# A change to a kernel

A Trainium2 kernel in raw Bass for eight cores. Each change is traced through the code before it is run; then its result is given, and at the end why.

## The inputs

From the reference program:

~~~python
D_MODEL = 1024
BATCH = 8
SEQ = 2048
DEPTH = 2
GRID_W = 64
CTX_LEN = 256
RET_HEADS = 4
RET_DIM = 64
RET_W = RET_HEADS * RET_DIM
RET_CHUNK = 128
MLA_HEADS = 8
MLA_NOPE = 64
MLA_ROPE = 32
MLA_V = 64
MLA_Q_RANK = 256
MLA_KV_RANK = 128
MLA_W = MLA_HEADS * MLA_V
POOL_GROUPS = 4
POOL_WINDOWS = (2, 4, 8, 16)
POOL_W = D_MODEL - RET_W - MLA_W
POOL_GDIM = POOL_W // POOL_GROUPS
MIX_W = RET_W + MLA_W + POOL_W
IN_SIZES = (RET_W, RET_W, RET_W, RET_W, MLA_Q_RANK, MLA_KV_RANK, MLA_ROPE, POOL_W)
IN_W = sum(IN_SIZES)
D_FF = 4 * D_MODEL
Q_BLOCK = 128
ROPE_BASE = 10000.0
EPS = 1e-6
def setup_inputs(seed: int = 0) -> dict:
    key = jax.random.key(seed)
    ks = jax.random.split(key, 20)
    f32 = jnp.float32
    def nrm(k, shape, fan_in):
        return jax.random.normal(k, shape, f32) * (fan_in ** -0.5)
    def gain(k, shape):
        return 1.0 + 0.02 * jax.random.normal(k, shape, f32)
    base = 1.0 - 2.0 ** (-5.0 - jnp.arange(RET_HEADS, dtype=f32))
    logit = jnp.log(base) - jnp.log1p(-base)
    ret_decay_logit = jnp.broadcast_to(logit, (DEPTH, 2, RET_HEADS)) + 0.1 * jax.random.normal(ks[12], (DEPTH, 2, RET_HEADS), f32)
    return {
        "x": jax.random.normal(ks[0], (BATCH, SEQ, D_MODEL), f32),
        "c": jax.random.normal(ks[1], (BATCH, D_MODEL), f32),
        "ctx": jax.random.normal(ks[2], (BATCH, CTX_LEN, D_MODEL), f32),
        "c_ctx": jax.random.normal(ks[3], (D_MODEL,), f32),
        "w_ada": nrm(ks[4], (DEPTH, D_MODEL, 6 * D_MODEL), D_MODEL),
        "b_ada": 0.01 * jax.random.normal(ks[5], (DEPTH, 6 * D_MODEL), f32),
        "norm_mix": gain(ks[6], (DEPTH, D_MODEL)),
        "w_in": nrm(ks[7], (DEPTH, D_MODEL, IN_W), D_MODEL),
        "q_norm": gain(ks[8], (DEPTH, MLA_Q_RANK)),
        "w_uq": nrm(ks[9], (DEPTH, MLA_Q_RANK, MLA_HEADS * (MLA_NOPE + MLA_ROPE)), MLA_Q_RANK),
        "kv_norm": gain(ks[10], (DEPTH, MLA_KV_RANK)),
        "w_ukv": nrm(ks[11], (DEPTH, MLA_KV_RANK, MLA_HEADS * (MLA_NOPE + MLA_V)), MLA_KV_RANK),
        "ret_decay_logit": ret_decay_logit,
        "w_pool": nrm(ks[13], (DEPTH, POOL_GROUPS, POOL_GDIM, POOL_GDIM), POOL_GDIM),
        "pool_scale": 1.0 + 0.1 * jax.random.normal(ks[14], (DEPTH, POOL_W), f32),
        "w_out": nrm(ks[15], (DEPTH, MIX_W, D_MODEL), MIX_W),
        "norm_mlp": gain(ks[16], (DEPTH, D_MODEL)),
        "w_ff1": nrm(ks[17], (DEPTH, D_MODEL, D_FF), D_MODEL),
        "w_ff2": nrm(ks[18], (DEPTH, D_FF, D_MODEL), D_FF),
        "norm_final": gain(ks[19], (D_MODEL,)),
    }
~~~

## The kernel

This version passes the check below. Parts that the changes do not touch are left out, as marked.

~~~python
import numpy as np
from contextlib import ExitStack
import concourse.bass as bass
import concourse.mybir as mybir
from concourse.bass_utils import run_bass_kernel_spmd
F32 = mybir.dt.float32
BF16 = mybir.dt.bfloat16
ALU = mybir.AluOpType
AF = mybir.ActivationFunctionType
AX = mybir.AxisListType
D = 1024
T = 2304
NT = 18
BLK = [(0, 256), (256, 512), (768, 512), (1280, 512), (1792, 512)]
EPS = 1e-6
SCALE_MLA = 96.0 ** -0.5
B_ORDER = [1, 0] + list(range(17, 1, -1))
# ... lines 18 to 21 left out
    def at(self, *key):
        return (self.sem, 0) if Sig.counting else (self.sem, self.n[key])
    def tick(self, *key):
        if Sig.counting:
            assert key not in self.n, key
            self.total += self.step
            self.n[key] = self.total
        else:
            self.told += self.step
            assert self.n[key] == self.told, (key, self.n[key], self.told)
        return self.sem, self.step
class Counting:
    def wait_ge(self, *a, **k):
        return self
# ... lines 36 to 55 left out
def qblocks(l):
    return [0, 1, 2, 3, 4] if l == 0 else [1, 2, 3, 4]
# ... lines 58 to 62 left out
    order = qorder(l)
# ... lines 64 to 69 left out
    for qi, bi in enumerate(order):
# ... lines 71 to 88 left out
def build_nc():
# ... lines 90 to 112 left out
    def bank(b, p0, p1, c0, c1):
        if b < 4:
            o = 512 * (b % 2)
            return ps2[b // 2][p0:p1, o + c0:o + c1]
        if b < 7:
            return ps1[b - 4][p0:p1, c0:c1]
        return psT32[p0:p1, c0:c1]
# ... lines 120 to 122 left out
    H = ar.alloc("H", [128, 8, T], BF16)
# ... lines 124 to 138 left out
    A12 = [ar.alloc("A1", [128, 2, 8, 2], F32), ar.alloc("A2", [128, 2, 8, 2], F32)]
    AF_ = ar.alloc("AFin", [128, 8], F32)
    lg = ar.alloc("lg", [128, 2, 2, 4], F32)
    lg2 = ar.alloc("lg2", [128, 2, 2, 2], F32)
    ones2 = ar.alloc("ones2", [128, 128], BF16)
    small = ar.alloc("small", [128, 64], F32)
    epsb = ar.alloc("epsb", [128, 4], F32)
    base = ar.off
    def own(name, shape, dt, off):
        return ar.alloc(name, shape, dt, off=base + off)
    WqA = own("WqA", [128, 8, 512], BF16, 0)
# ... lines 150 to 152 left out
    kr = own("kr", [128, 2, T], BF16, 16384)
    vbt = own("vbt", [128, NT, 256], BF16, 25600)
    Sbf = own("Sbf", [128, NT, 2, 2, 64], BF16, 34816)
    t1f = [own("t1f", [128, 512], F32, 44032 + 2048 * i) for i in range(2)]
    t2f = [own("t2f", [128, 512], F32, 48128 + 2048 * i) for i in range(2)]
# ... lines 158 to 160 left out
    Sf = [own("Sf", [128, 2, 64], F32, 52480 + 512 * i) for i in range(4)]
    Wv = own("Wv", [128, 8, 256], BF16, 54528)
    SD = [own("SD", [128, 2, 2, 2, 128], BF16, 54528 + 2048 * i) for i in range(2)]
    rope = [own("rope", [128, 2, 512], F32, 58624 + 4096 * i) for i in range(2)]
    kt = own("kt", [128, 4, 256], BF16, 66816)
    vw = [own("vw", [128, 512], BF16, 68864 + 1024 * i) for i in range(4)]
    mconst = own("mconst", [128, 4, 128], F32, 72960)
    efree = own("efree", [128, 2, 128], F32, 75008)
    mtmp = own("mtmp", [128, 2, 128], F32, 76032)
    WkA = own("WkA", [128, 8, 512], BF16, 79872)
    Ust = own("Ust", [128, NT, 2, 64], F32, 88064)
    Wvf = own("Wvf", [128, 8, 256], F32, 88064)
    qr = [own("qr", [128, 2, 512], BF16, 66816 + 2048 * i) for i in range(2)]
    qd = [own("qd", [128, 2, 512], BF16, 70912 + 2048 * i) for i in range(2)]
    sqr = own("sqr", [128, 2, 512], BF16, 75008)
    gs = own("gs", [128, 2, 512], F32, 77056)
    l1 = own("l1", [128, 2, 512], F32, 81152)
# ... lines 178 to 184 stand in the diff
    Wu = own("Wu", [128, 8, 256], BF16, 0)
    Wout_p = own("Wout_p", [128, 2, 1024], BF16, 4096)
# ... lines 187 to 213 left out
    vaug = ar.alloc("vaug", [128, NT, 4, 192], BF16)
    qTh = [ar.alloc("qTh", [128, 512], BF16) for _ in range(QRING)]
    PT = [ar.alloc("PT", [128, 1024], BF16) for _ in range(3)]
    mixm = [ar.alloc("mixm", [128, 4, 512], BF16) for _ in range(2)]
# ... lines 218 to 224 stand in the diff
    wada1 = own("wada", [128, 8, 1024], BF16, 79872)
    ost = [own("ost", [128, 512], F32, 79872 + 2048 * i) for i in range(4)]
    stack = ExitStack()
    def sig(name, step=1):
        return Sig(stack.enter_context(nc.semaphore(name)), step)
    x_in = [sig("x_in%d" % b, 16) for b in range(5)]
    const_in = sig("const_in", 16)
    wada_in = [sig("wada_in%d" % i, 16) for i in range(2)]
    wk_in, wq_in, wg_in, woutr_in = sig("wk_in", 16), sig("wq_in", 16), sig("wg_in", 16), sig("woutr_in", 16)
# ... lines 234 to 236 left out
    ang_in = [sig("angles_in%d" % i, 16) for i in range(2)]
    wuq_in, wukv_in, woutm_in = sig("wuq_in", 16), sig("wukv_in", 16), sig("woutm_in", 16)
    w1_in = [sig("w1_in%d" % i, 16) for i in range(3)]
    w2_in = [sig("w2_in%d" % i, 16) for i in range(3)]
    out_done = [sig("out_done%d" % i, 16) for i in range(4)]
    consts_set = sig("consts_set")
# ... lines 243 to 249 stand in the diff
    pl_pe, pl_act, pl_dve = sig("pool_pe"), sig("pool_act"), sig("pool_dve")
    mp_pe, mp_act, mp_dve = sig("mlaproj_pe"), sig("mlaproj_act"), sig("mlaproj_dve")
    kv_pe, kv_act, kv_dve = sig("kv_pe"), sig("kv_act"), sig("kv_dve")
    s_done, p_done, pv_done, side_pe = sig("s_done"), sig("p_done"), sig("pv_done"), sig("side_pe")
    at_dve, ones_set = sig("att_dve"), sig("ones_set")
# ... lines 255 to 257 left out
    ost_done = sig("ost_done")
# ... lines 259 to 266 left out
    def mod(l, vi, c, w):
        return modT[:, l, vi * 8 + c, w:w + 1]
    def xblk(c, bi):
        t0, n = BLK[bi]
        return X[:, c, t0:t0 + n]
# ... lines 272 to 276 left out
        sp.dma_start(out=cst[:, :], in_=cst_d).then_inc(*const_in.tick())
# ... lines 278 to 281 left out
        sp.dma_start(out=Wvf[:, :, :], in_=w_in_d[l].rearrange("(k p) n -> p k n", p=128)[:, :, 512:768]
                     ).then_inc(*wvf_in.tick(l))
    def sp_x(sp, bi):
        t0, n = BLK[bi]
        sp.dma_start(out=X[:, :, t0:t0 + n], in_=xT_d.rearrange("(c p) t -> p c t", p=128)[:, :, t0:t0 + n]
                     ).then_inc(*x_in[bi].tick())
# ... lines 288 to 370 left out
    def tiles_of(bi):
        return [0, 1] if bi == 0 else list(range(4 * bi - 2, 4 * bi + 2))
    def outs(l):
        return [4, 3, 2, 1] + ([0] if l == 0 else [])
# ... lines 375 to 377 left out
    def pool_wk(pool, l):
        wv = w_in_d[l].rearrange("(k p) n -> p k n", p=128)
        if l:
            pool.wait_ge(*ada_mm.at(1, 5))
        pool.dma_start(out=WkA[:, :, 0:256], in_=wv[:, :, 256:512]).then_inc(*wk_in.tick(l, 0))
        pool.dma_start(out=WkA[:, :, 256:512], in_=wv[:, :, 1984:2240]).then_inc(*wk_in.tick(l, 1))
    def pool_wq(pool, l):
        wv = w_in_d[l].rearrange("(k p) n -> p k n", p=128)
        if l:
            pool.wait_ge(*ff2_done.at(0, 6, 4, 7))
        else:
            pool.wait_ge(*h_done.at(0, 0, 4, 7))
        pool.dma_start(out=WqA[:, :, 0:256], in_=wv[:, :, 0:256]).then_inc(*wq_in.tick(l, 0))
# ... lines 391 to 401 stand in the diff
        what, bi = RT_USES[i]
        if i == 2 or i == 3:
            sp.wait_ge(*k_dve.at(l, "t", i - 1, 1))
# ... lines 405 to 411 stand in the diff
        sp.dma_start(out=rope[r][:, :, :], in_=ropeR_d.rearrange("p (a t) -> p a t", a=2)[:, :, (bi - 1) * 512:bi * 512]
                     ).then_inc(*rope_in[r].tick(l, what, bi))
# ... lines 414 to 427 left out
        sp.dma_start(out=mconst[:, :, :], in_=mconst_d.rearrange("p (a i) -> p a i", a=4)).then_inc(*rtab_in.tick(l, 0))
        sp.dma_start(out=efree[:, :, :], in_=efree_d.rearrange("p (a i) -> p a i", a=2)).then_inc(*rtab_in.tick(l, 1))
# ... lines 430 to 439 left out
    def act_ret_mask(act, l, h):
# ... lines 441 to 443 left out
        act.activation(out=mtmp[:, 0, :], in_=mconst[:, 0, :], func=AF.Exp,
                       scale=lg[:, l, 0, h:h + 1]).then_inc(*rt_act.tick(l, "m0", h))
# ... lines 446 to 477 left out
        ts = tiles_of(bi) if bi < 5 else []
        return [ts[0:2], ts[2:4]]
    def pe_states(pe, l):
# ... lines 481 to 520 left out
        for bi in range(5):
# ... lines 522 to 524 left out
                keys(bi + 1)
            if l == 0 and bi < 3:
# ... lines 527 to 533 stand in the diff
                for p in range(2):
# ... lines 535 to 540 stand in the diff
                if half == 0:
                    pe.wait_ge(*k_act.at(l, "kt", bi))
                sums(bi, half)
    def act_states(act, l):
        def values(bi, half):
            if pairs_of(bi)[half]:
                tb = pairs_of(bi)[half][1]
                act.wait_ge(*k_pe.at(l, "v", tb))
                act.activation(out=vbt[:, tb - 1:tb + 1, :],
                               in_=bank(4 + half, 0, 128, 0, 512).rearrange("p (a e) -> p a e", a=2),
                               func=AF.Copy).then_inc(*k_act.tick(l, "v", tb))
# ... lines 552 to 559 left out
        for bi in range(5):
# ... lines 561 to 572 left out
            for half in range(2):
                if bi < 4:
                    values(bi + 1, half)
                if pairs_of(bi)[half]:
# ... lines 577 to 579 left out
                    act.activation(out=Ust[:, tb - 1:tb + 1, :, :], in_=u5[:, :, :, 1, :],
                                   func=AF.Copy).then_inc(*k_act.tick(l, "ub", tb))
# ... lines 582 to 607 stand in the diff
            for p in range(2):
                dve.wait_ge(*k_pe.at(l, "k", bi, p))
                dve_rope(dve, k_dve, l, "k", bi, p, 2 * p, kr[:, p, t0:t0 + n], "kr")
        def values(bi, half):
            for j, tb in enumerate(pairs_of(bi)[half]):
                dve.wait_ge(*k_act.at(l, "v", tb + 1 - j))
# ... lines 614 to 616 left out
                dve.tensor_tensor(out=vw[tb % 4][:, :].rearrange("p (h d e) -> p h d e", h=4, d=2),
                                  in0=bc(pv, 2, [128, 4, 2, 64]), in1=bc(wk2[:, :, :], 3, [128, 4, 2, 64]),
                                  op=ALU.mult).then_inc(*k_dve.tick(l, "vw", tb))
# ... lines 620 to 627 left out
        for bi in range(5):
# ... lines 629 to 635 left out
            for half in range(2):
                for j, tb in enumerate(pairs_of(bi)[half]):
                    if j == 0:
                        dve.wait_ge(*k_act.at(l, "ub", tb + 1))
                    if tb >= 4:
                        dve.wait_ge(*sf_copied.at(l, tb - 4))
                    for p in range(2):
                        c0 = j * 256 + p * 128
                        u = bank(6, 0, 128, c0, c0 + 64)
                        if tb == 0:
                            dve.tensor_copy(out=Sf[0][:, p, :], in_=u).then_inc(*k_dve.tick(l, "sf", tb, p))
                            continue
                        dve.wait_ge(*k_dve.at(l, "sf", tb - 1, p))
                        dve.scalar_tensor_tensor(out=Sf[tb % 4][:, p, :], in0=Sf[(tb - 1) % 4][:, p, :],
                                                 scalar=G2[:, 0, p:p + 1], in1=u, op0=ALU.mult,
# ... lines 651 to 659 stand in the diff
                dve.scalar_tensor_tensor(out=Ust[:, tb, p, :], in0=Ust[:, s, p, :], scalar=G2[:, 1, p:p + 1],
                                         in1=Ust[:, tb, p, :], op0=ALU.mult,
# ... lines 662 to 708 stand in the diff
                        q0, c0 = (h % 2) * 64, (2 * c + h // 2) * 128
                        ins = pe.matmul(bank(sb[h % 2], 0, 128, c0, c0 + 128),
                                        kr[q0:q0 + 64, h // 2, tb * 128:(tb + 1) * 128],
# ... lines 712 to 741 stand in the diff
                    inter = [(d_, s) for d_, s in ((0, tb - 1 if tb else None), (1, slot_b(tb))) if s is not None]
                    for d_, s in inter:
                        ins = pe.matmul(bank(2 + p, q0, q0 + 64, c * 128, c * 128 + 128), Sbf[q0:q0 + 64, s, d_, p, :],
# ... lines 745 to 756 stand in the diff
    def pair(b, n):
        return ps2[b // 2][:, :].rearrange("p (a i) -> p a i", a=2)[:, :, 0:n]
    def act_outs(act, l):
        order = outs(l)
        def gate(i):
            bi = order[i]
            n = BLK[bi][1]
# ... lines 764 to 770 stand in the diff
        for i, bi in enumerate(order):
# ... lines 772 to 785 stand in the diff
        for i in range(4, len(upairs(l))):
# ... lines 787 to 806 stand in the diff
                                            in0=qr[i % 2][:, p, 0:nt * 128].rearrange("p (c i) -> p c i", c=nt),
                                            in1=bc(tabQ[:, d_, p, :], 1, [128, nt, 128]), op=ALU.mult)
            ins.then_inc(*o_dve.tick(l, "qb", bi))
        def gate(i):
            bi = order[i]
            n = BLK[bi][1]
            dve.wait_ge(*o_act.at(l, "l2", bi))
            dve.scalar_tensor_tensor(out=both(l2, n), in0=both(l2, n), scalar=0.5, in1=both(l1, n), op0=ALU.mult,
                                     op1=ALU.add).then_inc(*o_dve.tick(l, "cm", bi))
        def finish(i):
            bi = order[i]
            n = BLK[bi][1]
            dve.wait_ge(*o_act.at(l, "r", bi))
# ... lines 820 to 832 stand in the diff
                    dve.wait_ge(*o_pe.at(l, "o", order[i - 1]))
                for par in range(2):
                    dve.tensor_tensor(out=SD[g][:, par, :, :, :],
# ... lines 836 to 867 stand in the diff
                       ).then_inc(*woutp_in.tick(l))
        pool.wait_ge(*o_pe.at(l, "g", last))
# ... lines 870 to 874 left out
        tb = upairs(l)[i]
# ... lines 876 to 882 left out
    def act_u(act, l, i):
        tb = upairs(l)[i]
        act.wait_ge(*pl_pe.at(l, "u", i))
        act.activation(out=utok[:, tb:tb + 2, :], in_=bank(4 + i % 4, 0, 128, 0, 512).rearrange("p (a e) -> p a e", a=2),
                       func=AF.Copy).then_inc(*pl_act.tick(l, "u", i))
    def pe_pool(pe, l):
        order = qblocks(l)
        nu = len(upairs(l))
        def fold(half):
            for p in range(2):
                for par in range(2):
                    b = 2 * p + par
# ... lines 895 to 903 stand in the diff
        def pooled(i):
            bi = order[i]
            for p in range(2):
# ... lines 907 to 911 left out
                for j, tb in enumerate(tiles_of(bi)):
                    first, last = tb in (0, 2), tb in (1, NT - 1)
# ... lines 914 to 958 left out
        order = qblocks(l)
        for i, bi in enumerate(order):
# ... lines 961 to 971 left out
    def dve_pool(dve, l):
        for half in range(2):
            for p in range(2):
                for par in range(2):
                    b = 2 * p + par
                    dve.wait_ge(*pl_pe.at(l, "fold", half, b))
                    dve.tensor_copy(out=Wc[64 * par:64 * par + 64, p, half * 512:half * 512 + 512],
                                    in_=bank(b, 64 * par, 64 * par + 64, 0, 512)).then_inc(*pl_dve.tick(l, "fold", half, b))
# ... lines 980 to 982 left out
        for bi in qblocks(l):
# ... lines 984 to 986 left out
        if l == 0:
# ... lines 988 to 994 stand in the diff
                       ).then_inc(*wm2_in.tick(l))
    ANGLES = [("p", bi) for bi in range(1, 5)] + [("q", bi) for bi in range(1, 5)]
    def sp_angles(sp, l, what, bi):
        i = ANGLES.index((what, bi))
        if i >= 2:
            was, b0 = ANGLES[i - 2]
            sp.wait_ge(*(mp_dve.at(l, b0, "r2") if was == "p" else at_dve.at(l, "r1", b0, 1)))
        sp.dma_start(out=rq[i % 2][:, :, :], in_=ropeM_d.rearrange("p (a t) -> p a t", a=2)[:, :, (bi - 1) * 512:bi * 512]
                     ).then_inc(*ang_in[i % 2].tick(l, what, bi))
# ... lines 1004 to 1007 left out
        for bi in range(1, 5):
# ... lines 1009 to 1012 left out
        for bi in range(5):
# ... lines 1014 to 1048 left out
        for bi in range(5):
# ... lines 1050 to 1068 left out
        for bi in range(5):
# ... lines 1070 to 1115 left out
        old = qorder(l)[i // 8]
# ... lines 1117 to 1122 left out
        for bi in qorder(l):
# ... lines 1124 to 1145 left out
        for i, (what, j, bi) in enumerate(KV):
# ... lines 1147 to 1158 left out
        for i, (what, j, bi) in enumerate(KV):
# ... lines 1160 to 1171 left out
        for i, (what, j, bi) in enumerate(KV):
# ... lines 1173 to 1199 left out
        order = qorder(l)
# ... lines 1201 to 1292 left out
    def dve_att(dve, l):
        dve_kv(dve, l)
        order = qorder(l)
# ... lines 1296 to 1298 left out
        for st in att_steps(l):
# ... lines 1300 to 1322 left out
            elif st[0] == "qn":
                bi, j = st[1:]
                n = BLK[bi][1]
                b, _ = side.take("qn", bi, j)
# ... lines 1327 to 1332 left out
            elif st[0] == "fin":
# ... lines 1334 to 1338 left out
                dve.reciprocal(out=rden[o0:o0 + 64, 0:n],
                               in_=bank(4 + h % 2, d0, d0 + 64, 0, n)).then_inc(*at_dve.tick(l, "rden", bi, h))
                dve.wait_ge(*at_dve.at(l, "rden", bi, h))
                if qi >= 2 and h == 0:
                    dve.wait_ge(*side_pe.at(l, "w", order[qi - 2], 7))
                dve.tensor_tensor(out=mixm[qi % 2][o0:o0 + 64, h // 2, 0:n], in0=bank(4 + h % 2, o0, o0 + 64, 0, n),
                                  in1=rden[o0:o0 + 64, 0:n], op=ALU.mult).then_inc(*at_dve.tick(l, "mix", bi, h))
            elif st[0] == "w":
                bi, oc = st[1:]
                if bi != order[-1]:
                    b, _ = side.take("x", bi, oc)
# ... lines 1350 to 1355 stand in the diff
    def mlp_jobs(l):
        return [(g, bi) for g in range(8) for bi in qblocks(l)]
# ... lines 1358 to 1360 left out
    def norm_prev(key, back=1):
        i = norm_seq().index(key)
        return norm_seq()[i - back] if i >= back else None
    def ahead(l, k):
        return (l, 1, qblocks(l)[k]) if k < len(qblocks(l)) else None
# ... lines 1366 to 1368 left out
    def pool_mlp(pool, l):
        last = qorder(l)[-1]
        for g in range(8):
            s = g % 3
            if g == 0:
# ... lines 1374 to 1379 stand in the diff
            pool.dma_start(out=W1[s][:, :, :],
                           in_=w_ff1_d[l].rearrange("(k p) n -> p k n", p=128)[:, :, g * 512:(g + 1) * 512]
                           ).then_inc(*w1_in[s].tick(l, g))
            pool.dma_start(out=W2[s][:, :, :],
                           in_=w_ff2_d[l, g * 512:(g + 1) * 512, :].rearrange("(k p) n -> p k n", p=128)
# ... lines 1385 to 1390 stand in the diff
        for k in range(len(jobs) + 1):
            if k < len(jobs):
# ... lines 1393 to 1400 left out
    def norm_bufs(key):
        i = norm_seq().index(key) % 2
        if key[:2] == (0, 0):
            return n_sq, n_rs[i], n_tf, 7
        return m_sq, m_rs[i], m_tf, 0 if key in (ahead(0, 0), ahead(1, 0)) else 7
    def pe_norm_block(pe, key):
        n = BLK[key[2]][1]
        sq, _, _, b = norm_bufs(key)
# ... lines 1409 to 1414 left out
    def act_norm_squares(act, key):
        l, p, bi = key
        t0, n = BLK[bi]
        if norm_prev(key):
            act.wait_ge(*ss_done.at(*norm_prev(key)))
        if p == 1:
            act.wait_ge(*at_dve.at(l, "x", bi, 7))
# ... lines 1422 to 1425 left out
        act.activation(out=norm_bufs(key)[0][:, :, 0:n], in_=X[:, :, t0:t0 + n], func=AF.Square).then_inc(*sq_done.tick(*key))
    def act_norm_root(act, key):
        l, p, bi = key
        n = BLK[bi][1]
# ... lines 1430 to 1450 stand in the diff
        _, rs, tf, _ = norm_bufs(key)
        dve.wait_ge(*rs_done.at(*key))
# ... lines 1453 to 1459 stand in the diff
                    dve.wait_ge(*out_done[c % 4].at(*was))
# ... lines 1461 to 1473 stand in the diff
        u = 0
        last = qorder(l)[-1]
# ... lines 1476 to 1569 left out
    def sp_final(sp):
        bs = qblocks(1)
# ... lines 1572 to 1578 stand in the diff
            sp.wait_ge(*out_done[i].at(bs[-1], 4 + i))
    def pe_program(pe):
# ... lines 1581 to 1618 left out
    def pool_program(pool):
# ... lines 1620 to 1623 left out
        for l in range(2):
# ... lines 1625 to 1635 left out
                pool_ada(pool, 0, 5)
# ... lines 1637 to 1645 stand in the diff
            sp_ret(sp, l)
# ... lines 1647 to 1755 left out
~~~

## The check

Each version is built for the chip and then run in the instruction-level simulator with its race detector on. The run must end, and the outputs must be finite and agree with the reference within bounds. A version can fail by a data race, a semaphore race, a deadlock, NaN or inf, wrong values, a read of memory that it has not written, or a refusal by the build. The simulator fills memory that was never written with NaN and refuses most reads of bytes that still belong to an earlier tile.

## Change 1, to the kernel above

~~~diff
--- before.py
+++ after.py
@@ -178,7 +178,7 @@
     l2 = own("l2", [128, 2, 512], F32, 85248)
     mixr = own("mixr", [128, 2, T], BF16, 89344)
     n_sq = own("sq", [128, 8, 512], BF16, 0)
-    n_tf = [own("tmpf", [128, 512], F32, 8192 + 2048 * i) for i in range(2)]
+    n_tf = [own("tmpf", [128, 512], F32, 8192 + 2048 * i) for i in range(3)]
     n_rs = [own("rs", [128, 512], F32, (77056, 14336)[i]) for i in range(2)]
     wada0 = [own("wada", [128, 8, 1024], BF16, 16384 + 16384 * i) for i in range(2)]
     wadaP = own("wada", [128, 8, 1024], BF16, 67584)
@@ -218,7 +218,7 @@
     W1 = [own("W1", [128, 8, 512], BF16, (0, 34816, 51200)[i]) for i in range(3)]
     W2 = [own("W2", [128, 4, 1024], BF16, (8192, 43008, 59392)[i]) for i in range(3)]
     m_sq = own("sq", [128, 8, 512], BF16, 18432)
-    m_tf = [own("tmpf", [128, 512], F32, 26624 + 2048 * i) for i in range(2)]
+    m_tf = [own("tmpf", [128, 512], F32, (26624, 28672, 16384)[i]) for i in range(3)]
     m_rs = [own("rs", [128, 512], F32, 30720 + 2048 * i) for i in range(2)]
     rl = [own("rl", [128, 512], F32, 67584 + 2048 * i) for i in range(2)]
     h1 = [own("h1", [128, 4, 512], BF16, 71680 + 4096 * i) for i in range(2)]
@@ -243,7 +243,7 @@
     small_act, small_dve = sig("small_act"), sig("small_dve")
     ada_mm, mod_set, a_set = sig("ada_mm"), sig("mod_set"), sig("a_set")
     sq_done, ss_done, ln_done, rs_done = sig("sq_done"), sig("ss_done"), sig("ln_done"), sig("rs_done")
-    tf_done, h_done = sig("tf_done"), sig("h_done")
+    tf_done, h_done = {0: sig("tf_done_dve"), 1: sig("tf_done_pool")}, sig("h_done")
     rt_act, rt_dve = sig("rettab_act"), sig("rettab_dve")
     k_pe, k_act, k_dve, sf_copied = sig("states_pe"), sig("states_act"), sig("states_dve"), sig("states_copied")
     o_pe, o_act, o_dve = sig("retout_pe"), sig("retout_act"), sig("retout_dve")
@@ -391,11 +391,17 @@
         pool.dma_start(out=WqA[:, :, 256:512], in_=wv[:, :, 1728:1984]).then_inc(*wq_in.tick(l, 1))
         pool.dma_start(out=Wg[:, :, :], in_=wv[:, :, 768:1024]).then_inc(*wg_in.tick(l))
     def pool_ret(pool, l):
-        for tb in range(NT):
-            if tb == 6 and l == 0:
+        if l == 0:
+            pool_norm_block(pool, (0, 0, 0))
+            pool_norm_block(pool, (0, 0, 1))
+        for bi in range(5):
+            if l == 0 and bi < 3:
+                pool_norm_block(pool, (0, 0, bi + 2))
+            for tb in tiles_of(bi):
+                pool.wait_ge(*k_dve.at(l, "sf", tb, 1))
+                pool.tensor_copy(out=Sbf[:, tb, 0, :, :], in_=Sf[tb % 4][:, :, :]).then_inc(*sf_copied.tick(l, tb))
+            if l == 0 and bi == 2:
                 pool_wq(pool, l)
-            pool.wait_ge(*k_dve.at(l, "sf", tb, 1))
-            pool.tensor_copy(out=Sbf[:, tb, 0, :, :], in_=Sf[tb % 4][:, :, :]).then_inc(*sf_copied.tick(l, tb))
     RT_USES = [("k", 1), ("k", 2), ("k", 3), ("k", 4), ("q", 2), ("q", 1)]
     RT_BUF = [0, 1, 0, 1, 1, 0]
     def sp_rope(sp, l, i):
@@ -405,7 +411,7 @@
         elif i == 4:
             sp.wait_ge(*o_dve.at(l, "t", 4, 1))
         elif i == 5:
-            sp.wait_ge(*o_dve.at(l, "t", 3, 1))
+            sp.wait_ge(*o_dve.at(l, "t", 3, 0))
         elif l:
             sp.wait_ge(*ff2_done.at(0, 5, 4, 7))
         r = RT_BUF[i]
@@ -527,7 +533,7 @@
                 pe.wait_ge(*ln_done.at(0, 0, bi + 2))
             elif l and bi == 0:
                 pe.wait_ge(*ln_done.at(1, 0, 4))
-            pe.wait_ge(*(k_dve.at(l, "kr", bi) if bi else k_dve.at(l, "t", 0, 1)))
+            pe.wait_ge(*(k_dve.at(l, "kr", bi, 1) if bi else k_dve.at(l, "t", 0, 1)))
             if bi:
                 pe.wait_ge(*k_act.at(l, "kt", bi - 1))
             for j, tb in enumerate(tiles_of(bi)):
@@ -535,6 +541,9 @@
                     ins = pe.transpose(psT[:, j * 256 + p * 128:j * 256 + p * 128 + 128],
                                        kr[:, p, tb * 128:(tb + 1) * 128], ident[:, :])
             ins.then_inc(*k_pe.tick(l, "tr", bi))
+            if bi == 4:
+                pe.wait_ge(*wq_in.at(l, 1))
+                pe_queries(pe, l, 0, 0)
             for half in range(2):
                 if bi < 4:
                     values(bi + 1, half)
@@ -582,26 +591,26 @@
                 if l == 0 and bi < 2 and half == 0:
                     act_norm_squares(act, (0, 0, bi + 3))
         act_ret_decays(act, l)
-        for bi in (0, 4, 3, 2, 1):
-            ts = tiles_of(bi)
-            act.wait_ge(*k_dve.at(l, "sb", ts[0], 1))
-            act.activation(out=Sbf[:, ts[0]:ts[-1] + 1, 1, :, :], in_=Ust[:, ts[0]:ts[-1] + 1, :, :],
-                           func=AF.Copy).then_inc(*k_act.tick(l, "sb", bi))
+        act_back(act, l, 0)
+        act_back(act, l, 4)
+    def act_back(act, l, bi):
+        ts = tiles_of(bi)
+        act.wait_ge(*k_dve.at(l, "sb", ts[0], 1))
+        act.activation(out=Sbf[:, ts[0]:ts[-1] + 1, 1, :, :], in_=Ust[:, ts[0]:ts[-1] + 1, :, :],
+                       func=AF.Copy).then_inc(*k_act.tick(l, "sb", bi))
     def dve_rope(dve, sg, l, what, bi, p, ba, out, key):
         n = BLK[bi][1]
         if bi == 0:
             dve.tensor_copy(out=out, in_=bank(ba, 0, 128, 0, n)).then_inc(*sg.tick(l, "t", bi, p))
         else:
             tab, there = rope_tab(l, what, bi)
-            if p == 0:
-                dve.wait_ge(*there)
+            dve.wait_ge(*there)
             dve.tensor_tensor(out=t1f[p][:, :], in0=bank(ba, 0, 128, 0, n), in1=tab[:, 0, :], op=ALU.mult)
             dve.tensor_tensor(out=t2f[p][:, :], in0=bank(ba + 1, 0, 128, 0, n), in1=tab[:, 1, :],
                               op=ALU.mult).then_inc(*sg.tick(l, "t", bi, p))
             dve.wait_ge(*sg.at(l, "t", bi, p))
-            ins = dve.tensor_tensor(out=out, in0=t1f[p][:, :], in1=t2f[p][:, :], op=ALU.add)
-            if p == 1:
-                ins.then_inc(*sg.tick(l, key, bi))
+            dve.tensor_tensor(out=out, in0=t1f[p][:, :], in1=t2f[p][:, :],
+                              op=ALU.add).then_inc(*sg.tick(l, key, bi, p))
     def dve_states(dve, l):
         def keys(bi):
             t0, n = BLK[bi]
@@ -651,9 +660,11 @@
                                                  op1=ALU.add).then_inc(*k_dve.tick(l, "sf", tb, p))
                 if bi < 4:
                     values(bi + 1, half)
-    def dve_scan_back(dve, l):
-        for tb in B_ORDER[1:]:
+    def dve_scan_back(dve, l, bi):
+        for tb in reversed(tiles_of(bi)):
             s = slot_b(tb)
+            if s is None:
+                continue
             for p in range(2):
                 if s != B_ORDER[0]:
                     dve.wait_ge(*k_dve.at(l, "sb", s, p))
@@ -662,47 +673,43 @@
                                          op1=ALU.add).then_inc(*k_dve.tick(l, "sb", tb, p))
     QB = ((0, 1), (6, 7))
     SB0, SB1 = (4, 5), (2, 3)
+    def pe_queries(pe, l, i, p):
+        bi = outs(l)[i]
+        t0, n = BLK[bi]
+        if i == 0 and p == 0:
+            pe.wait_ge(*k_dve.at(l, "t", 4, 0))
+        elif i == 0:
+            pe.wait_ge(*k_dve.at(l, "sf", NT - 1, 1))
+            pe.wait_ge(*k_act.at(l, "kt", 4))
+        elif p == 0:
+            pe.wait_ge(*o_dve.at(l, "gs", outs(l)[i - 1]))
+        else:
+            pe.wait_ge(*o_dve.at(l, "t", outs(l)[i - 1], 1))
+        for s in range(2 if bi else 1):
+            for k in range(8):
+                ins = pe.matmul(bank(QB[p][s], 0, 128, 0, n), WqA[:, k, s * 256 + p * 128:s * 256 + p * 128 + 128],
+                                H[:, k, t0:t0 + n], start=k == 0, stop=k == 7)
+        ins.then_inc(*o_pe.tick(l, "q", bi, p))
     def pe_outs(pe, l):
         order = outs(l)
-        free = {b: k_act.at(l, "kt", 4) for b in (7,)}
-        free[6] = k_dve.at(l, "sf", NT - 1, 1)
-        for b in (0, 1):
-            free[b] = k_dve.at(l, "t", 4, 0)
-        for b in (2, 3):
-            free[b] = k_dve.at(l, "t", 4, 1)
-        for b in (4, 5):
-            free[b] = k_dve.at(l, "vw", NT - 1)
-        def queries(i):
+        def squares(i):
             bi = order[i]
-            t0, n = BLK[bi]
-            for p in range(2):
-                for s in range(2 if bi else 1):
-                    b = QB[p][s]
-                    pe.wait_ge(*free[b])
-                    free[b] = o_dve.at(l, "t", bi, p)
-                    for k in range(8):
-                        ins = pe.matmul(bank(b, 0, 128, 0, n), WqA[:, k, s * 256 + p * 128:s * 256 + p * 128 + 128],
-                                        H[:, k, t0:t0 + n], start=k == 0, stop=k == 7)
-                ins.then_inc(*o_pe.tick(l, "q", bi, p))
-        def squares(bi):
             n = BLK[bi][1]
             pe.wait_ge(*o_act.at(l, "sq", bi))
+            pe.wait_ge(*o_dve.at(l, "o", bi))
             for p in range(2):
-                pe.wait_ge(*free[p])
-                free[p] = o_act.at(l, "l2", bi)
-                ins = pe.matmul(bank(p, 0, 128, 0, n), ones2[:, :], sqr[:, p, 0:n], start=True, stop=True)
+                ins = pe.matmul(bank(2 + p, 0, 128, 0, n), ones2[:, :], sqr[:, p, 0:n], start=True, stop=True)
             ins.then_inc(*o_pe.tick(l, "ss", bi))
-        pe.wait_ge(*wq_in.at(l, 1))
-        pe.wait_ge(*wg_in.at(l))
-        queries(0)
-        for i, bi in enumerate(order):
-            t0, n = BLK[bi]
-            pe.wait_ge(*o_dve.at(l, "qr" if bi else "t", bi, *(() if bi else (1,))))
+        def scores(i):
+            bi = order[i]
+            for p in range(2):
+                pe.wait_ge(*(o_dve.at(l, "qr", bi, p) if bi else o_dve.at(l, "t", bi, p)))
             for g in range(len(tiles_of(bi)) // 2):
                 sb = (SB0, SB1)[g]
-                for par in range(2):
-                    pe.wait_ge(*free[sb[par]])
-                    free[sb[par]] = o_dve.at(l, "SD", bi, g, par)
+                if g == 0:
+                    pe.wait_ge(*(o_dve.at(l, "SD", order[i - 1], 0, 1) if i else k_dve.at(l, "vw", NT - 1)))
+                else:
+                    pe.wait_ge(*(o_act.at(l, "l2", order[i - 1]) if i else k_dve.at(l, "t", 4, 1)))
                 for c in range(2):
                     tb = tiles_of(bi)[2 * g + c]
                     for h in range(4):
@@ -712,30 +719,28 @@
                                         qr[i % 2][q0:q0 + 64, h // 2, (2 * g + c) * 128:(2 * g + c + 1) * 128],
                                         start=True, stop=True)
                 ins.then_inc(*o_pe.tick(l, "s", bi, g))
-            if i:
-                squares(order[i - 1])
+        def gate(i):
+            bi = order[i]
+            t0, n = BLK[bi]
+            pe.wait_ge(*o_dve.at(l, "t", bi, 0))
             for p in range(2):
-                pe.wait_ge(*free[p])
-                free[p] = o_dve.at(l, "gs", bi)
                 for k in range(8):
                     ins = pe.matmul(bank(p, 0, 128, 0, n), Wg[:, k, p * 128:(p + 1) * 128], H[:, k, t0:t0 + n],
                                     start=k == 0, stop=k == 7)
             ins.then_inc(*o_pe.tick(l, "g", bi))
-            if i + 1 < len(order):
-                queries(i + 1)
-            pe.wait_ge(*o_dve.at(l, "qb", bi))
-            pe.wait_ge(*k_act.at(l, "sb", 1))
-            pe.wait_ge(*sf_copied.at(l, NT - 1))
-            for b in (2, 3):
-                pe.wait_ge(*free[b])
-                free[b] = o_dve.at(l, "o", bi)
+        def products(i):
+            bi = order[i]
+            pe.wait_ge(*o_dve.at(l, "SD", bi, len(tiles_of(bi)) // 2 - 1, 1))
+            if i:
+                pe.wait_ge(*o_act.at(l, "l2", order[i - 1]))
             for c, tb in enumerate(tiles_of(bi)):
-                if c % 2 == 0:
-                    pe.wait_ge(*o_dve.at(l, "SD", bi, c // 2, 1))
                 for h in range(4):
                     q0, p = (h % 2) * 64, h // 2
                     pe.matmul(bank(2 + p, q0, q0 + 64, c * 128, c * 128 + 128), vbt[:, tb, h * 64:(h + 1) * 64],
                               SD[c // 2][:, h % 2, c % 2, p, :], start=c == 0, stop=False)
+            pe.wait_ge(*o_dve.at(l, "qb", bi))
+            pe.wait_ge(*k_act.at(l, "sb", bi))
+            pe.wait_ge(*sf_copied.at(l, NT - 1))
             for c, tb in enumerate(tiles_of(bi)):
                 for h in range(4):
                     q0, p = (h % 2) * 64, h // 2
@@ -745,12 +750,26 @@
                                         qd[d_][q0:q0 + 64, p, c * 128:(c + 1) * 128],
                                         start=False, stop=d_ == inter[-1][0] and tb == tiles_of(bi)[-1])
             ins.then_inc(*o_pe.tick(l, "o", bi))
+        pe_queries(pe, l, 0, 1)
+        pe.wait_ge(*wg_in.at(l))
+        for i in range(len(order)):
+            if i:
+                squares(i - 1)
+            if i + 1 < len(order):
+                pe_queries(pe, l, i + 1, 1)
+            scores(i)
+            gate(i)
+            products(i)
+            if i + 1 < len(order):
+                pe_queries(pe, l, i + 1, 0)
         pe.wait_ge(*wu_in.at(l))
         for i in range(len(upairs(l))):
             if i == 4:
-                squares(order[-1])
-            if i < 4:
-                pe.wait_ge(*free[4 + i])
+                squares(len(order) - 1)
+            if i in (0, 1):
+                pe.wait_ge(*o_dve.at(l, "SD", order[-1], 0, i))
+            elif i in (2, 3):
+                pe.wait_ge(*o_dve.at(l, "t", order[-1], 1))
             pe_u(pe, l, i)
     def both(t, n):
         return t[:, :, 0:n]
@@ -764,7 +783,7 @@
             act.wait_ge(*o_pe.at(l, "ss", bi))
             if i:
                 act.wait_ge(*o_dve.at(l, "y", order[i - 1]))
-            act.activation(out=both(l2, n), in_=pair(0, n), func=AF.Ln, bias=epsb[:, 1:2],
+            act.activation(out=both(l2, n), in_=pair(2, n), func=AF.Ln, bias=epsb[:, 1:2],
                            scale=1.0 / 64.0).then_inc(*o_act.tick(l, "l2", bi))
             act.wait_ge(*o_dve.at(l, "cm", bi))
             act.activation(out=both(l2, n), in_=both(l2, n), func=AF.Exp, scale=-1.0).then_inc(*o_act.tick(l, "r", bi))
@@ -772,14 +791,16 @@
             n = BLK[bi][1]
             if i:
                 gate(i - 1)
+            act.wait_ge(*o_pe.at(l, "o", bi))
+            if i:
+                act.wait_ge(*o_pe.at(l, "ss", order[i - 1]))
+            act.activation(out=both(sqr, n), in_=pair(2, n), func=AF.Square).then_inc(*o_act.tick(l, "sq", bi))
             act.wait_ge(*o_dve.at(l, "gs", bi))
             act.activation(out=both(l1, n), in_=both(gs, n), func=AF.Exp, scale=-1.0).then_inc(*o_act.tick(l, "e", bi))
             act.wait_ge(*o_act.at(l, "e", bi))
             act.activation(out=both(l1, n), in_=both(l1, n), func=AF.Ln, bias=epsb[:, 2:3]).then_inc(*o_act.tick(l, "l1", bi))
-            act.wait_ge(*o_pe.at(l, "o", bi))
-            if i:
-                act.wait_ge(*o_pe.at(l, "ss", order[i - 1]))
-            act.activation(out=both(sqr, n), in_=pair(2, n), func=AF.Square).then_inc(*o_act.tick(l, "sq", bi))
+            if i + 1 < len(order) and order[i + 1]:
+                act_back(act, l, order[i + 1])
         for i in range(4):
             act_u(act, l, i)
         gate(len(order) - 1)
@@ -787,20 +808,20 @@
             act_u(act, l, i)
     def dve_outs(dve, l):
         order = outs(l)
-        def queries(i):
+        def queries(i, p):
             bi = order[i]
             n = BLK[bi][1]
-            for p in range(2):
-                dve.wait_ge(*o_pe.at(l, "q", bi, p))
-                if i >= 2 and p == 0:
-                    dve.wait_ge(*o_pe.at(l, "s", order[i - 2], len(tiles_of(order[i - 2])) // 2 - 1))
-                dve_rope(dve, o_dve, l, "q", bi, p, QB[p][0], qr[i % 2][:, p, 0:n], "qr")
+            dve.wait_ge(*o_pe.at(l, "q", bi, p))
+            if i >= 2:
+                dve.wait_ge(*o_pe.at(l, "s", order[i - 2], len(tiles_of(order[i - 2])) // 2 - 1))
+            dve_rope(dve, o_dve, l, "q", bi, p, QB[p][0], qr[i % 2][:, p, 0:n], "qr")
         def decays(i):
             bi = order[i]
             nt = len(tiles_of(bi))
             if i:
                 dve.wait_ge(*o_pe.at(l, "o", order[i - 1]))
-            dve.wait_ge(*(o_dve.at(l, "qr", bi) if bi else o_dve.at(l, "t", bi, 1)))
+            for p in range(2):
+                dve.wait_ge(*(o_dve.at(l, "qr", bi, p) if bi else o_dve.at(l, "t", bi, p)))
             for d_ in range(2):
                 for p in range(2):
                     ins = dve.tensor_tensor(out=qd[d_][:, p, 0:nt * 128].rearrange("p (c i) -> p c i", c=nt),
@@ -820,13 +841,17 @@
             t0 = BLK[bi][0]
             dve.tensor_tensor(out=mixr[:, :, t0:t0 + n], in0=both(gs, n), in1=both(l2, n),
                               op=ALU.mult).then_inc(*o_dve.tick(l, "y", bi))
-        queries(0)
+        queries(0, 0)
+        dve.wait_ge(*k_act.at(l, "ub", NT - 1))
+        dve_scan_back(dve, l, 0)
+        dve_scan_back(dve, l, 4)
+        queries(0, 1)
         dve.wait_ge(*rt_act.at(l, "tq"))
-        decays(0)
-        dve_scan_back(dve, l)
-        dve.wait_ge(*k_act.at(l, "sb", 1))
         for i, bi in enumerate(order):
             n = BLK[bi][1]
+            if i:
+                queries(i, 0)
+                gate(i - 1)
             for g in range(len(tiles_of(bi)) // 2):
                 dve.wait_ge(*o_pe.at(l, "s", bi, g))
                 if g == 0 and i:
@@ -836,32 +861,30 @@
                                       in0=bank((SB0, SB1)[g][par], 0, 128, 0, 512).rearrange("p (c q i) -> p c q i", c=2, q=2),
                                       in1=bc(Mtab[:, par, :, :], 1, [128, 2, 2, 128]),
                                       op=ALU.mult).then_inc(*o_dve.tick(l, "SD", bi, g, par))
-            if i:
-                gate(i - 1)
+            decays(i)
+            if i + 1 < len(order) and order[i + 1]:
+                dve_scan_back(dve, l, order[i + 1])
             if i:
                 finish(i - 1)
+                dve.wait_ge(*o_dve.at(l, "y", order[i - 1]))
             dve.wait_ge(*o_pe.at(l, "g", bi))
-            if i:
-                dve.wait_ge(*o_dve.at(l, "y", order[i - 1]))
             dve.tensor_scalar(out=both(gs, n), in0=pair(0, n), scalar1=-40.0, scalar2=None,
                               op0=ALU.max).then_inc(*o_dve.tick(l, "gs", bi))
             if i + 1 < len(order):
-                queries(i + 1)
+                queries(i + 1, 1)
             dve.wait_ge(*o_act.at(l, "sq", bi))
             dve.wait_ge(*o_act.at(l, "e", bi))
             dve.wait_ge(*o_dve.at(l, "gs", bi))
             dve.tensor_tensor(out=both(gs, n), in0=pair(2, n), in1=both(gs, n), op=ALU.mult).then_inc(*o_dve.tick(l, "o", bi))
-            if i + 1 < len(order):
-                decays(i + 1)
         dve_wps(dve, l)
         gate(len(order) - 1)
         finish(len(order) - 1)
     def pool_pool(pool, l):
         last = outs(l)[-1]
-        pool.wait_ge(*o_dve.at(l, "t", 1, 1))
+        pool.wait_ge(*o_dve.at(l, "t", 1, 0))
         pool.dma_start(out=bands[:, :, :], in_=bands_d.rearrange("p (a i) -> p a i", a=20)).then_inc(*bands_in.tick(l))
         pool.dma_start(out=WplT[:, :, :], in_=w_pool_d[l].rearrange("p (a c) -> p a c", a=2)).then_inc(*wpl_in.tick(l))
-        pool.wait_ge(*o_pe.at(l, "q", last, 1))
+        pool.wait_ge(*o_pe.at(l, "q", last, 0))
         pool.dma_start(out=Wu[:, :, :], in_=w_in_d[l].rearrange("(k p) n -> p k n", p=128)[:, :, 1440:1696]
                        ).then_inc(*wu_in.tick(l))
         pool.dma_start(out=Wout_p[:, :, :], in_=w_out_d[l, 768:1024, :].rearrange("(k p) n -> p k n", p=128)
@@ -895,9 +918,9 @@
                     if half:
                         pe.wait_ge(*pl_dve.at(l, "fold", 0, b))
                     elif b >= 2:
-                        pe.wait_ge(*o_dve.at(l, "o", outs(l)[-1]))
+                        pe.wait_ge(*o_act.at(l, "l2", outs(l)[-1]))
                     else:
-                        pe.wait_ge(*o_act.at(l, "l2", outs(l)[-1]))
+                        pe.wait_ge(*o_dve.at(l, "gs", outs(l)[-1]))
                     pe.matmul(bank(b, 64 * par, 64 * par + 64, 0, 512), Wps[64 * par:64 * par + 64, p, :],
                               Wout_p[64 * par:64 * par + 64, p, half * 512:half * 512 + 512], start=True,
                               stop=True).then_inc(*pl_pe.tick(l, "fold", half, b))
@@ -988,7 +1011,7 @@
             dve_ada(dve, 0, 3)
     def pool_mproj(pool, l):
         pool.wait_ge(*o_pe.at(l, "o", outs(l)[-1]))
-        pool.wait_ge(*o_dve.at(l, "qr", 1))
+        pool.wait_ge(*o_dve.at(l, "qr", 1, 0))
         pool.dma_start(out=Wm1[:, :, :], in_=w_in_d[l].rearrange("(k p) n -> p k n", p=128)[:, :, 1024:1440]
                        ).then_inc(*wm1_in.tick(l))
         pool.dma_start(out=Wm2[:, :, :], in_=w_in_d[l].rearrange("(k p) n -> p k n", p=128)[:, :, 1632:1728]
@@ -1350,6 +1373,7 @@
                 else:
                     b = LAST_W[oc]
                     if oc == 0:
+                        dve.wait_ge(*at_dve.at(l, "mix", bi, 7))
                         dve_norm_block(dve, ahead(l, 0))
                 dve.wait_ge(*side_pe.at(l, "w", bi, oc))
                 xupdate(dve, l, 2, oc, bi, b).then_inc(*at_dve.tick(l, "x", bi, oc))
@@ -1374,6 +1398,7 @@
                 pool.wait_ge(*side_pe.at(l, "qn", last, 3))
                 pool.wait_ge(*kpe_in.at(l, 7))
             elif g == 1:
+                pool_norm_block(pool, ahead(l, 0))
                 pool.wait_ge(*side_pe.at(l, "w", last, 7))
             elif g >= 3:
                 pool.wait_ge(*ff2_done.at(l, g - 3, 4, 7))
@@ -1385,6 +1410,14 @@
                            ).then_inc(*w2_in[s].tick(l, g))
             if l == 0 and g >= 2:
                 pool_ada(pool, 1, g - 2)
+            if g == 2:
+                for k in range(1, len(qblocks(l))):
+                    pool_norm_block(pool, ahead(l, k))
+        if l == 0:
+            pool_wk(pool, 1)
+            pool_wq(pool, 1)
+        for bi in qblocks(l):
+            pool_norm_block(pool, (l + 1, 0, bi))
     def mlp_uses(l):
         out = []
         jobs = mlp_jobs(l)
@@ -1430,21 +1463,31 @@
         _, rs, _, b = norm_bufs(key)
         act.wait_ge(*ss_done.at(*key))
         old = norm_prev(key, 2)
-        if old:
-            act.wait_ge(*(tf_done.at(*old, 7) if old[0] < 2 else ost_done.at(old[2], 7)))
+        for c in (6, 7) if old else ():
+            act.wait_ge(*(ost_done.at(old[2], c) if (old[0], c) == (2, 6) else tf_done[c % 2].at(*old, c)))
         act.activation(out=rs[:, 0:n], in_=bank(b, 0, 128, 0, n), func=AF.Ln, bias=epsb[:, 0:1]).then_inc(*ln_done.tick(*key))
         act.wait_ge(*ln_done.at(*key))
         act.activation(out=rs[:, 0:n], in_=rs[:, 0:n], func=AF.Exp, scale=-0.5).then_inc(*rs_done.tick(*key))
     def act_norm_shift(act, key):
         l, p, bi = key
         t0, n = BLK[bi]
+        tf, w = norm_bufs(key)[2], int(bi == 0)
         if l == 2:
+            for c in range(1, 8, 2):
+                was = (bi, c - 4) if c >= 4 else (bi - 1, c + 4) if bi > 1 else None
+                if was:
+                    act.wait_ge(*out_done[c % 4].at(*was))
+                act.wait_ge(*tf_done[1].at(*key, c))
+                act.activation(out=ost[c % 4][:, 0:n], in_=tf[c % 3][:, 0:n], func=AF.Copy,
+                               scale=AF_[:, c:c + 1]).then_inc(*h_done.tick(*key, c))
             return
         act.wait_ge(*mod_set.at(l, 3 * p))
+        act.wait_ge(*a_set.at(l, p, 1))
         for c in range(8):
-            act.wait_ge(*tf_done.at(*key, c))
-            act.activation(out=H[:, c, t0:t0 + n], in_=norm_bufs(key)[2][c % 2][:, 0:n], func=AF.Identity,
-                           bias=mod(l, 3 * p, c, int(bi == 0))).then_inc(*h_done.tick(*key, c))
+            act.wait_ge(*tf_done[c % 2].at(*key, c))
+            act.activation(out=H[:, c, t0:t0 + n], in_=tf[c % 3][:, 0:n], func=AF.Identity,
+                           scale=A12[p][:, l, c, w:w + 1] if c % 2 else 1.0,
+                           bias=mod(l, 3 * p, c, w)).then_inc(*h_done.tick(*key, c))
     def dve_norm_block(dve, key):
         l, p, bi = key
         n = BLK[bi][1]
@@ -1453,7 +1496,7 @@
         if l < 2:
             dve.wait_ge(*a_set.at(l, p, 1))
         old = norm_prev(key)
-        for c in range(8):
+        for c in range(0, 8, 2):
             if l == 2:
                 was = (bi, c - 4) if c >= 4 else (old[2], c + 4) if old[0] == 2 else None
                 if was:
@@ -1461,13 +1504,33 @@
                 dve.scalar_tensor_tensor(out=ost[c % 4][:, 0:n], in0=xblk(c, bi), scalar=AF_[:, c:c + 1], in1=rs[:, 0:n],
                                          op0=ALU.mult, op1=ALU.mult).then_inc(*ost_done.tick(bi, c))
                 continue
-            if c >= 2:
-                dve.wait_ge(*h_done.at(*key, c - 2))
+            if c >= 3:
+                dve.wait_ge(*h_done.at(*key, c - 3))
             elif old:
-                dve.wait_ge(*h_done.at(*old, c + 6))
-            dve.scalar_tensor_tensor(out=tf[c % 2][:, 0:n], in0=xblk(c, bi),
+                dve.wait_ge(*h_done.at(*old, (6, 7, 5)[c]))
+            dve.scalar_tensor_tensor(out=tf[c % 3][:, 0:n], in0=xblk(c, bi),
                                      scalar=A12[p][:, l, c, int(bi == 0):int(bi == 0) + 1], in1=rs[:, 0:n],
-                                     op0=ALU.mult, op1=ALU.mult).then_inc(*tf_done.tick(*key, c))
+                                     op0=ALU.mult, op1=ALU.mult).then_inc(*tf_done[0].tick(*key, c))
+    def pool_norm_block(pool, key):
+        l, p, bi = key
+        n = BLK[bi][1]
+        _, rs, tf, _ = norm_bufs(key)
+        pool.wait_ge(*rs_done.at(*key))
+        old = norm_prev(key)
+        for c in range(1, 8, 2):
+            if l == 2:
+                if c >= 7:
+                    pool.wait_ge(*h_done.at(*key, c - 6))
+                elif old[0] == 2 and c == 1:
+                    pool.wait_ge(*h_done.at(*old, 7))
+                elif old[0] == 2:
+                    pool.wait_ge(*h_done.at(*old, {3: 3, 5: 5}[c]))
+            elif c >= 3:
+                pool.wait_ge(*h_done.at(*key, c - 3))
+            elif old:
+                pool.wait_ge(*h_done.at(*old, (6, 7, 5)[c]))
+            pool.tensor_tensor(out=tf[c % 3][:, 0:n], in0=xblk(c, bi), in1=rs[:, 0:n],
+                               op=ALU.mult).then_inc(*tf_done[1].tick(*key, c))
     def pe_mlp(pe, l):
         jobs = mlp_jobs(l)
         uses = mlp_uses(l)
@@ -1572,7 +1635,7 @@
         for bi in bs:
             t0, n = BLK[bi]
             for c in range(8):
-                sp.wait_ge(*ost_done.at(bi, c))
+                sp.wait_ge(*(h_done.at(2, 0, bi, c) if c % 2 else ost_done.at(bi, c)))
                 sp.dma_start(out=outT_d[c * 128:(c + 1) * 128, t0 - 256:t0 - 256 + n],
                              in_=ost[c % 4][:, 0:n]).then_inc(*out_done[c % 4].tick(bi, c))
         for i in range(4):
@@ -1637,9 +1700,6 @@
             stage_over(pool, "pool", l, "proj")
             pool_ones(pool, l)
             pool_mlp(pool, l)
-            if l == 0:
-                pool_wk(pool, 1)
-                pool_wq(pool, 1)
     def sp_program(sp):
         sp_setup(sp)
         for l in range(2):
~~~

### Trace

1. Hunks in order.
 - `n_tf`, `m_tf`: three buffers; the new ones are at 12288 and 16384.
 - `tf_done` splits into a DVE and a Pool semaphore.
 - `pool_ret`: Pool norm blocks, and `pool_wq` moves.
 - `sp_rope`: the gate becomes `t` 3,0.
 - `pe_states`: `kr` key per p; query half (4,0) goes to banks 0,1 early.
 - `act_back`: the Sbf/Ust copy per block. `dve_rope`: one key per p.
 - `dve_scan_back`: per block.
 - `pe_outs`: reordered over banks 0 to 7; squares move to banks 2,3.
 - `act_outs`, `dve_outs`: reordered; the back scan and copy are interleaved (Ust, l2, mixr).
 - `pool_pool`, fold, `pool_mproj`: new gates.
 - Attention tail, `pool_mlp`, norm functions, `sp_final`, `pool_program`: odd channels go to Pool and ACT.

2. Three tf slots. In a norm, c uses slot c%3: slot 0 holds 0,3,6, slot 1 holds 1,4,7, slot 2 holds 2,5. The wait `h_done.at(*key, c - 3)` matches the previous reader, and `(6, 7, 5)[c]` matches the old block's last readers. DVE ticks c 0,2,4,6 on `tf_done[0]` and Pool ticks 1,3,5,7 on `tf_done[1]`, so each semaphore has one incrementing engine. ACT waits `tf_done[c % 2]`. Pool's `tensor_tensor` has SBUF operands only, which is legal as far as the memory goes, since of SBUF and PSUM the Trainium skill's GPSIMD page bars only PSUM. ACT's new scale operand `A12` is covered by `a_set.at(l, p, 1)`. This closes.

3. Final norm. Pool writes slots 1,0,2,1 for c=1,3,5,7. c=7 waits `h_done` c=1; c=1 of the next block waits old 7; c=3 and c=5 wait old 3 and 5. ACT writes `ost[1]` and `ost[3]` behind `out_done[c % 4]`. SP waits `h_done` for odd c and `ost_done` for even c. This closes.

4. Does `m_tf[2]` at 16384..18432 meet `kr`, which starts at 16384? `kr[:, 0, 0:256]` takes 16384..16896. In layer 1 the printed wait of the DVE copy for block 0 is `k_pe.at(l, "k", bi, p)`. The last reader of slot 2 is ACT on (1,0,4), c=5, while DVE's own last norm step waits `h_done` c=3. The PE waits before block 0's key matmul are left out, so this race is possible and not proved.

5. Rope gates. For i≥1 DVE runs `queries(i + 1, 1)` at the end of an iteration and `queries(i, 0)` at the start of the next, so p=1 comes before p=0. `t` 3,0 is therefore the later reader of the table. For block 4, p=0 comes first, and the gate for `("q", 2)` keeps `t` 4,1. Both close.

6. PSUM banks. Query half p=0 writes banks 0,1 after `gs` of the previous block. p=1 writes 6,7 after `t` p=1. Scores g=0 write 4,5 after the earlier SD, and g=1 write 2,3 after `l2`. Products write 2,3 after SD of the last g. Squares write 2,3 after both `sq` and `o`. At i=0, bank 6 is covered by `sf` NT-1, with `ub` waited for on DVE, and bank 7 by `kt` 4. This closes.

7. Early q(4,0) and `qr[0]` over `kt` (66816). o_pe `q` no longer follows the sums on PE. DVE, however, waits `k_act.at(l, "ub", tb + 1)` before its last `sf`, and ACT's `ub` copy reads the sums that consumed `kt`. That closes it as far as the printed lines go.

8. Which buffers share bytes with `Ust` now that the back scan runs inside the loop? `Ust` is 88064 + 512·tb, ending at 97280. `l2` is [128,2,512] F32 at 85248..89344. `mixr` is at 89344..98560. Tile 2 of Ust is 89088..89600, and its p=0 half, 89088..89344, is exactly `l2[:, 1, 448:512]`. The earlier code ran the whole scan and then `dve.wait_ge(*k_act.at(l, "sb", 1))` before the loop. Both are removed, so the overlay needs some other order.

9. Run of the loop, l=0, order [4,3,2,1,0].
 - Before the loop: `dve_scan_back(dve, l, 0)` and 4.
 - i=0: scan of block 3. i=1: scan of block 2. i=2: scan of block 1, tiles 5,4,3,2.
 - ACT at its i=1 runs `gate(0)`, which writes all of `l2`. So Ust[2] p=0 is overwritten one iteration before the scan reads it.

10. Is the i=2 scan at least ordered against `l2`? DVE at i=2: `queries(2, 0)`, then `gate(1)`, which waits `o_act` `l2` for block 3 and ticks `cm`; then SD, `decays(2)`, `dve_scan_back` of block 1, and only then `finish(1)`, which waits `r`. ACT meanwhile: `act.wait_ge(*o_dve.at(l, "cm", bi))`, then `act.activation(out=both(l2, n), in_=both(l2, n), func=AF.Exp, scale=-1.0)`, which ticks `r`.

11. Between `cm` and the scan, DVE waits o_pe `s` for block 2, o_pe `o` of block 3, and its own counts `qr` and `sb`. PE's scores g=1 wait `l2`, the Ln, not `r`. ACT's next `sq` comes after the Exp, but nothing DVE waits for before the scan depends on that. So ACT's in-place Exp over 89088..89344 and DVE's read-and-write of `Ust[:, 2, 0, :]` in the same bytes are unordered. The engines are independent processors, by the Trainium skill's architecture page, so only a semaphore could separate them. This is a data race. Layer 1, with order [4,3,2,1], has it again at i=2.

12. mixr against Ust. `finish(0)` at i=1 writes block 4, t 1792..2303: for p=0, bytes 92928..93952. Ust tile 9 is 92672..93184, so its p=1 half is overwritten. ACT reads tile 9 in `act_back(act, l, 2)` at the end of its i=1, after `e` of block 3. That waits `gs` of block 3, which DVE issues after waiting `y` of block 4. The read is ordered after the overwrite, so Sbf tile 9, backward, p=1, takes mixr bytes. Tile 8 uses slot 9, so its retention output is wrong on every schedule. The bytes are bf16 pairs read as F32, probably finite.

13. Does the copy of block 1 also matter? Ust[2] feeds Sbf slot 2, which no tile follows in `B_ORDER`, so its wrong value is not used. The scan's write does land in `l2` and may spoil 64 columns of gate values there, depending on timing.

14. Pool order for deadlock. Norm (0,0,bi+2) comes before the Sbf copies of bi. For layer 1, `pool_wk` and `pool_wq` come before the (1,0,*) norms; their waits are `ada_mm` (1,5) and `ff2_done` (0,6,4,7). The place of `ada_mm` (1,5) on PE is left out. No cycle shows in the printed lines. In `pool_mlp`, the ahead norms precede the g=3 wait, which needs them, so that order holds.

15. Weighing. The overlay of Ust by `l2` and `mixr` lost its guard. At least two consequences follow: an unordered pair (Exp on `l2` against the block 1 scan) and an ordered overwrite that gives wrong values. The race is present in the semaphore order whatever the timing, and it would be reported while the program runs, before outputs are compared. The `kr` case in step 4 would add a second race. The forecast is failure by a data race, with wrong values as the alternative.

Verdict before the run: it fails with a data race (chance of passing: 4 in 100).

### Result

The version read memory that it had not written, or went out of bounds.

~~~text
RuntimeError: Attempt to read data for sbuf tensor Ust_48_90 (id: 53) accessed memory that's potentially conflicting with
  - mixr_58_100 (line 51, 
~~~

## Trying a fix

Step 12 found it: the message's `Ust_48_90` (id 53) is the buffer read there, `mixr_58_100` its overlay; the text is cut after "line 51,". Scans and copies must all precede `gate(0)`, which also closes step 11. Step 4's `kr` overlay likely needs a wait too.

~~~diff
--- before.py
+++ after.py
@@ -617,4 +617,6 @@
             for p in range(2):
                 dve.wait_ge(*k_pe.at(l, "k", bi, p))
+                if l and bi == 0 and p == 0:
+                    dve.wait_ge(*h_done.at(1, 0, 4, 5))
                 dve_rope(dve, k_dve, l, "k", bi, p, 2 * p, kr[:, p, t0:t0 + n], "kr")
         def values(bi, half):
@@ -800,6 +802,7 @@
             act.wait_ge(*o_act.at(l, "e", bi))
             act.activation(out=both(l1, n), in_=both(l1, n), func=AF.Ln, bias=epsb[:, 2:3]).then_inc(*o_act.tick(l, "l1", bi))
-            if i + 1 < len(order) and order[i + 1]:
-                act_back(act, l, order[i + 1])
+            if i == 0:
+                for back in (3, 2, 1):
+                    act_back(act, l, back)
         for i in range(4):
             act_u(act, l, i)
@@ -863,6 +866,7 @@
                                       op=ALU.mult).then_inc(*o_dve.tick(l, "SD", bi, g, par))
             decays(i)
-            if i + 1 < len(order) and order[i + 1]:
-                dve_scan_back(dve, l, order[i + 1])
+            if i == 0:
+                for back in (3, 2, 1):
+                    dve_scan_back(dve, l, back)
             if i:
                 finish(i - 1)
~~~

`act_back` waits for `sb` and now runs on ACT before `gate(0)` writes `l2`; `finish(0)` waits for `r` before it writes `mixr`. Both overlays then follow every use of Ust, and the scans need nothing later. The `kr` wait could deadlock if left-out lines put that norm after the first copy, which is unlikely. A race in Pool's new norm work, hidden so far by the early stop, is the larger risk. Chance of passing: 66 in 100.

The patched version failed with a data race.

~~~text
RaceCondition: Single-core race (core 0)
WRITE(l2_57_99) without proper synchronization with prior op READ(Ust_48_90) which is Activation instruction #104, but this WRITE is only synchronized with Activation instructions through #100.
Prior Instruction I-15048 : ACT Activation out=[dt.bfloat16@Sbf_22_64_set+640:[[4608, 128], [256, 4], [1, 128]]] in=[dt.float32@Ust_48_90_set+256:[[2304, 128], [1, 512]], 0, 1, 0] func=ActivationFunctionType.Copy  update:S[states_act]++1
Current Instruction I-15050 : ACT Activation out=[dt.float32@l2_57_99_set:[[1024, 128], [1, 1024]]] in=[dt.float32@ps2_1_set:[[1024, 128], [1, 1024]], dt.float32@epsb_15_57_set+1:[[4, 128], [1, 1]], 0.015625, 0] func=ActivationFunctionType.Ln  update:S[retout_act]++1
~~~

### A second try, on top of the first

The message shows that the refused read is gone; the first patch fell short in ordering the copies on their own engine. I-15048 is `act_back`'s copy of block 1: its input starts at element 256 of Ust, tile 2, byte 89088, inside `l2`. I-15050 is the Ln of `gate(0)`, which writes `l2` from 85248 to 89344. Both run on ACT, and the copy is instruction #104, while the Ln is synchronized only through #100: its waits for `ss` and, further back, `e` cover nothing that came after `l1`. Program order alone does not count here. The repair makes ACT wait for the last copy's own count, `sb` of block 1, before the first `l2` write. That place also covers `mixr`, since `finish(0)` waits for `r`, which follows.

~~~diff
--- before.py
+++ after.py
@@ -786,4 +786,6 @@
             if i:
                 act.wait_ge(*o_dve.at(l, "y", order[i - 1]))
+            else:
+                act.wait_ge(*k_act.at(l, "sb", 1))
             act.activation(out=both(l2, n), in_=pair(2, n), func=AF.Ln, bias=epsb[:, 1:2],
                            scale=1.0 / 64.0).then_inc(*o_act.tick(l, "l2", bi))
~~~

The count for block 1 is the last tick of `states_act` in a layer, issued at i=0, so the wait is met and covers the copies of blocks 3, 2 and 1. `finish(0)` inherits it through `r`, and DVE's scans through the copies' waits for `sb`. No cycle arises. What remains is whatever lies behind this point: the early `qr` write, the split norms in the attention tail, and the added `kr` wait in layer 1. Chance of passing: 64 in 100.

The patched version passed the check.

The pass confirms, in the simulator and not on a chip, the order of copies, `l2` and `mixr`. The fault is cured with more order than needed. "Scans and copies must all precede `gate(0)`" is right for the scans and too strict for the copies. Of the tiles in blocks 3, 2 and 1, only tile 2 meets `l2`, so its scan and the copy of block 1 must come before `gate(0)`. The scans of blocks 3 and 2 come before that scan in the chain, since each tile reads the slot before it. Only the copies of blocks 3 and 2 could come later, as long as they precede `finish(0)`. The interleaving of blocks 2 and 1 with later iterations is given up. The `kr` wait guesses at left-out lines; no run tested it alone.

## Why change 1 failed

The deciding rule stands in the check: most reads of bytes that still belong to an earlier tile are refused. Before the change, the whole scan and `dve.wait_ge(*k_act.at(l, "sb", 1))` stood ahead of the loop and protected these bytes. The message names `Ust` and `mixr` but, as printed, neither the tile nor the reading instruction; that it is ACT's copy of tile 9 follows from the order of the code and the byte ranges.

A chip would be harmed too: by the code's own order, Sbf slot 9 takes gated output for its backward p=1 state, which tile 8 uses.

The trace in hindsight. Step 12 found the fault but gave only its effect on the values: "wrong on every schedule" and "The bytes are bf16 pairs read as F32, probably finite." It never applied the stated refusal of a read of another tile's bytes.

Step 15 then ranked the race of step 11 above it: "it would be reported while the program runs, before outputs are compared." The refused read also happens during the run, and earlier: ACT's i=1 against a scan of block 1 in i=2. The refused read was therefore the outcome to forecast.

Step 11 missed the same rule. `Ust[:, 2, 0, :]` already lay under `l2`, written by `gate(0)`, before that scan. A refused read there is likely, but not run.

The patched version has neither fault, although `l2` and `mixr` still share bytes with `Ust`: both are now written after the copies. The first try showed that this order needs a wait or an explicit drain, not program order alone.

The possible `m_tf[2]` and `kr` race of step 4 was reported in no run. Both tries carried the wait against it, so their runs neither prove that race nor rule it out.

To carry over. When a change interleaves a scan or copy with later work in a kernel that overlays buffers at fixed offsets, compute each overlaid byte range per tile and check that its last use, read or write, precedes the new owner's first write, with a wait or an explicit drain between them even when both are on one compute engine. An ordered overwrite followed by an old-name read is, for most reads, a refused read under this check, before any comparison of values.
